# A change to a kernel

A Trainium2 kernel in raw Bass for eight cores. Each change is traced through the code before it is run; then its result is given, and at the end why.

## The reference

~~~python
import jax, jax.numpy as jnp
from jax import lax
import numpy as np
D_MODEL = 1024
BATCH = 16
SEQ = 2048
DEPTH = 2
N_MIXERS = 2
N_HGRN_LAYERS = (DEPTH + N_MIXERS - 1) // N_MIXERS
N_CONV_LAYERS = DEPTH // N_MIXERS
MEM_LEN = 256
HGRN_HEADS = 8
HGRN_DIM = D_MODEL // HGRN_HEADS
HGRN_CHUNK = 64
CONV_WIDTH = 31
XATTN_HEADS = 4
XATTN_DIM = D_MODEL // XATTN_HEADS
D_FF = 2816
RMS_EPS = 1e-6
LN_EPS = 1e-5
kernel_name = "hgrn2_conformer_conv_interleaved_macaron_memxattn"
def rms_norm(x, g):
    xf = x.astype(jnp.float32)
    y = xf * lax.rsqrt(jnp.mean(xf * xf, axis=-1, keepdims=True) + RMS_EPS)
    return (y * g.astype(jnp.float32)).astype(x.dtype)
def layer_norm(x, g, b):
    xf = x.astype(jnp.float32)
    mu = jnp.mean(xf, axis=-1, keepdims=True)
    var = jnp.mean(jnp.square(xf - mu), axis=-1, keepdims=True)
    y = (xf - mu) * lax.rsqrt(var + LN_EPS)
    return (y * g.astype(jnp.float32) + b.astype(jnp.float32)).astype(x.dtype)
def swiglu_ffn(h, w_in, w_out):
    gate, up = jnp.split(h @ w_in, 2, axis=-1)
    return (jax.nn.silu(gate) * up) @ w_out
def hgrn2_mixer(h, w_in, head_norm, w_out, lb):
    B, S, D = h.shape
    n_chunks = S // HGRN_CHUNK
    f32 = jnp.float32
    q, f, i, g = jnp.split(h @ w_in, 4, axis=-1)
    q = jax.nn.silu(q.astype(f32))
    ff = f.astype(f32)
    lbf = lb.astype(f32)
    log_forget = jnp.log(lbf + (1.0 - lbf) * jax.nn.sigmoid(ff))
    k = (1.0 - lbf) * jax.nn.sigmoid(-ff)
    v = i.astype(f32)
    def to_chunks(t):
        return t.reshape(B, n_chunks, HGRN_CHUNK, HGRN_HEADS, HGRN_DIM).transpose(1, 0, 3, 2, 4)
    causal = jnp.tril(jnp.ones((HGRN_CHUNK, HGRN_CHUNK), dtype=bool))
    def chunk_step(state, inp):
        qb, kb, vb, gb = inp
        G = jnp.cumsum(gb, axis=2)
        o_inter = jnp.einsum('bhtk,bhkv->bhtv', qb * jnp.exp(G), state)
        diff = G[:, :, :, None, :] - G[:, :, None, :, :]
        decay = jnp.exp(jnp.where(causal[None, None, :, :, None], diff, -jnp.inf))
        scores = jnp.einsum('bhtk,bhsk,bhtsk->bhts', qb, kb, decay)
        o_intra = jnp.einsum('bhts,bhsv->bhtv', scores, vb)
        G_last = G[:, :, -1:, :]
        k_dec = kb * jnp.exp(G_last - G)
        new_state = state * jnp.exp(G_last[:, :, 0, :, None]) + jnp.einsum('bhsk,bhsv->bhkv', k_dec, vb)
        return new_state, o_inter + o_intra
    state0 = jnp.zeros((B, HGRN_HEADS, HGRN_DIM, HGRN_DIM), f32)
    _, o = lax.scan(chunk_step, state0, (to_chunks(q), to_chunks(k), to_chunks(v), to_chunks(log_forget)))
    o = o.transpose(1, 0, 3, 2, 4).reshape(B, S, HGRN_HEADS, HGRN_DIM).astype(h.dtype)
    o = rms_norm(o, head_norm.reshape(HGRN_HEADS, HGRN_DIM)).reshape(B, S, D)
    o = o * jax.nn.silu(g)
    return o @ w_out
def conformer_conv_mixer(h, w_in, b_in, dw, dw_b, ln_g, ln_b, w_out, b_out):
    D = h.shape[-1]
    a, gate = jnp.split(h @ w_in + b_in, 2, axis=-1)
    u = a * jax.nn.sigmoid(gate)
    u = lax.conv_general_dilated(
        u, dw.astype(u.dtype)[:, None, :], window_strides=(1,),
        padding=[(CONV_WIDTH - 1, 0)],
        dimension_numbers=('NWC', 'WIO', 'NWC'), feature_group_count=D) + dw_b
    u = jax.nn.silu(layer_norm(u, ln_g, ln_b))
    return u @ w_out + b_out
def memory_cross_attention(h, mem_n, wq, wkv, wo):
    B, S, D = h.shape
    q = (h @ wq).reshape(B, S, XATTN_HEADS, XATTN_DIM)
    k, v = jnp.split(mem_n @ wkv, 2, axis=-1)
    k = k.reshape(B, MEM_LEN, XATTN_HEADS, XATTN_DIM)
    v = v.reshape(B, MEM_LEN, XATTN_HEADS, XATTN_DIM)
    s = jnp.einsum('bshd,bmhd->bhsm', q, k).astype(jnp.float32) * (XATTN_DIM ** -0.5)
    p = jax.nn.softmax(s, axis=-1).astype(v.dtype)
    o = jnp.einsum('bhsm,bmhd->bshd', p, v).reshape(B, S, D)
    return o @ wo
def setup_inputs(seed: int = 0) -> dict:
    key = jax.random.key(seed)
    ks = iter(jax.random.split(key, 40))
    D, F, L = D_MODEL, D_FF, DEPTH
    nA, nB = N_HGRN_LAYERS, N_CONV_LAYERS
    def w(shape, fan_in):
        return jax.random.normal(next(ks), shape, jnp.float32) * (fan_in ** -0.5)
    def gain(shape):
        return 1.0 + 0.02 * jax.random.normal(next(ks), shape, jnp.float32)
    def bias(shape):
        return 0.02 * jax.random.normal(next(ks), shape, jnp.float32)
    return {
        "x": jax.random.normal(next(ks), (BATCH, SEQ, D), jnp.float32),
        "mem": jax.random.normal(next(ks), (BATCH, MEM_LEN, D), jnp.float32),
        "ffn1_norm": gain((L, D)),
        "ffn1_w_in": w((L, D, 2 * F), D),
        "ffn1_w_out": w((L, F, D), F),
        "mix_norm": gain((L, D)),
        "hgrn_w_in": w((nA, D, 4 * D), D),
        "hgrn_head_norm": gain((nA, D)),
        "hgrn_w_out": w((nA, D, D), D),
        "hgrn_lb_logits": 0.1 * jax.random.normal(next(ks), (nA + 1, D), jnp.float32),
        "conv_w_in": w((nB, D, 2 * D), D),
        "conv_b_in": bias((nB, 2 * D)),
        "conv_dw": w((nB, CONV_WIDTH, D), CONV_WIDTH),
        "conv_dw_b": bias((nB, D)),
        "conv_ln_g": gain((nB, D)),
        "conv_ln_b": bias((nB, D)),
        "conv_w_out": w((nB, D, D), D),
        "conv_b_out": bias((nB, D)),
        "xattn_norm": gain((L, D)),
        "xattn_wq": w((L, D, D), D),
        "xattn_wkv": w((L, D, 2 * D), D),
        "xattn_wo": w((L, D, D), D),
        "ffn2_norm": gain((L, D)),
        "ffn2_w_in": w((L, D, 2 * F), D),
        "ffn2_w_out": w((L, F, D), F),
        "mem_norm": gain((D,)),
        "final_norm": gain((D,)),
    }
def reference(x, mem, ffn1_norm, ffn1_w_in, ffn1_w_out, mix_norm,
              hgrn_w_in, hgrn_head_norm, hgrn_w_out, hgrn_lb_logits,
              conv_w_in, conv_b_in, conv_dw, conv_dw_b, conv_ln_g, conv_ln_b, conv_w_out, conv_b_out,
              xattn_norm, xattn_wq, xattn_wkv, xattn_wo,
              ffn2_norm, ffn2_w_in, ffn2_w_out, mem_norm, final_norm):
    mem_n = rms_norm(mem, mem_norm)
    lower_bounds = jnp.cumsum(jax.nn.softmax(hgrn_lb_logits.astype(jnp.float32), axis=0), axis=0)
    h = x
    for layer in range(DEPTH):
        h = h + 0.5 * swiglu_ffn(rms_norm(h, ffn1_norm[layer]), ffn1_w_in[layer], ffn1_w_out[layer])
        hn = rms_norm(h, mix_norm[layer])
        j = layer // N_MIXERS
        if layer % N_MIXERS == 0:
            mixed = hgrn2_mixer(hn, hgrn_w_in[j], hgrn_head_norm[j], hgrn_w_out[j], lower_bounds[j])
        else:
            mixed = conformer_conv_mixer(hn, conv_w_in[j], conv_b_in[j], conv_dw[j], conv_dw_b[j],
                                         conv_ln_g[j], conv_ln_b[j], conv_w_out[j], conv_b_out[j])
        h = h + mixed.astype(h.dtype)
        h = h + memory_cross_attention(rms_norm(h, xattn_norm[layer]), mem_n,
                                       xattn_wq[layer], xattn_wkv[layer], xattn_wo[layer])
        h = h + 0.5 * swiglu_ffn(rms_norm(h, ffn2_norm[layer]), ffn2_w_in[layer], ffn2_w_out[layer])
    return rms_norm(h, final_norm)
~~~

## The kernel

This version passes the check below. Parts that the changes do not touch are left out, as marked.

~~~python
import numpy as np
import concourse.bass as bass
import concourse.mybir as mybir
from concourse.bass_utils import run_bass_kernel_spmd
F32 = mybir.dt.float32
BF16 = mybir.dt.bfloat16
AF = mybir.ActivationFunctionType
ALU = mybir.AluOpType
D = 1024
KC = 8
FF = 2816
FC = 22
# ... lines 13 to 19 left out
SILU = "silu_and_others"
# ... lines 21 to 29 left out
        self.lo = lo
class Prog:
# ... lines 32 to 50 left out
    def op(self, eng, fn, reads=(), writes=(), dma=False, d=None, nbytes=0, tbl=None, part=False, after=(), brk=False):
        idx = len(self.ops)
        deps = set(after)
        bank = None
        for k in reads:
            w = self.last_w.get(k)
            if w is not None:
                deps.add(w)
            if k[0] == "ps":
                bank = k[1]
                self.bank_ops.setdefault(bank, []).append(idx)
        for k in writes:
            w = self.last_w.get(k)
            if w is not None:
                deps.add(w)
            deps.update(self.readers.get(k, ()))
            if k[0] == "ps":
                bank = k[1]
                self.bank_ops.setdefault(bank, []).append(idx)
        deps.discard(idx)
        if d is None:
            d = {"pe": 216.0, "act": 600.0, "dve": 710.0, "pool": 1270.0, "sp": 60.0}[eng]
            if dma and eng == "pool":
                d = 950.0
        self.ops.append(dict(eng=eng, fn=fn, deps=deps, dma=dma, signal=False, d=d, bank=bank, nbytes=nbytes, tbl=tbl, part=part, brk=brk))
        for k in reads:
            self.readers.setdefault(k, set()).add(idx)
        for k in writes:
            self.last_w[k] = idx
            self.readers[k] = set()
        return idx
# ... lines 82 to 260 left out
    def emit(self, sems, dma_sems):
# ... lines 262 to 297 left out
        half = len(dma_sems) // 2
# ... lines 299 to 318 left out
        def run(eng_name, eng):
            waited = {}
            for i in order[eng_name]:
# ... lines 322 to 339 left out
                ins = o["fn"](eng)
# ... lines 341 to 352 left out
class ABuf:
    def __init__(self, arena, off_bytes, n, dtype):
        esz = 4 if dtype == F32 else 2
        assert off_bytes % 4 == 0
        nb = n * esz
        assert nb % 4 == 0
# ... lines 359 to 362 left out
        self.ap = a if dtype == F32 else a.bitcast(BF16)
        assert tuple(self.ap.shape) == (128, n), (self.ap.shape, n)
    def keys(self, lo=0, hi=None):
        hi = self.n if hi is None else hi
        b0 = self.off + lo * self.esz
        b1 = self.off + hi * self.esz
        return [("pg", i) for i in range(b0 // PG, (b1 - 1) // PG + 1)]
class Carver:
# ... lines 371 to 377 left out
    def take(self, n, dtype):
        esz = 4 if dtype == F32 else 2
        nb = (n * esz + PG - 1) // PG * PG
        assert self.off + nb <= self.nbytes, ("arena overflow", self.off, nb, self.nbytes)
        b = ABuf(self.arena, self.off, n, dtype)
        self.off += nb
        return b
def build(T=2048, NSEQ=2, stages=None, dump=None):
    NT = T // 128
    NB = T // 512
    ALL = ["ffn1_0", "mix_0", "xattn_0", "ffn2_0", "ffn1_1", "mix_1", "xattn_1", "ffn2_1", "final"]
    stages = ALL if stages is None else stages
    nc = bass.Bass("TRN2", target_bir_lowering=False)
    def din(name, shape):
        return nc.dram_tensor(name, list(shape), F32, kind="ExternalInput").ap()
    x_d = din("x", [NSEQ, T, D])
    mem_d = din("mem", [NSEQ, MEM, D])
    ffn_norm_d = [din("ffn1_norm", [2, D]), din("ffn2_norm", [2, D])]
    ffn_win_d = [din("ffn1_w_in", [2, FC, 128, 2048]), din("ffn2_w_in", [2, FC, 128, 2048])]
    ffn_wout_d = [din("ffn1_w_out", [2, FC, 128, D]), din("ffn2_w_out", [2, FC, 128, D])]
    mix_norm_d = din("mix_norm", [2, D])
    hg_win_d = din("hgrn_w_in", [KC, 128, 4 * KC * 128])
# ... lines 400 to 406 stand in the diff
    xa_wq_d = din("xattn_wq", [2, 2, 128, KC * 512])
    xa_wkv_d = din("xattn_wkv", [2, 4, 128, KC * 512])
    xa_wo_d = din("xattn_wo", [2, 2, 128, KC * 512])
    mem_norm_d = din("mem_norm", [D])
    fin_norm_d = din("final_norm", [D])
    y_d = nc.dram_tensor("y", [NSEQ, T, D], F32, kind="ExternalOutput").ap()
    dbg_d = nc.dram_tensor("dbg", [128, 8, 512], F32, kind="ExternalOutput").ap() if dump is not None else None
    HNT_B = KC * T * 2
    ARENA_B = HNT_B + 92 * 1024
    from contextlib import ExitStack
    es = ExitStack()
    with es:
        def sb(name, shape, dt):
            return es.enter_context(nc.sbuf_tensor(name, list(shape), dt))
        h = sb("h", [128, NT, D], F32)
        arena = sb("arena", [128, ARENA_B // 4], F32)
# ... lines 423 to 426 left out
        ones = sb("ones", [128, 128], BF16)
        maskT = sb("maskT", [128, 128], BF16)
        stat = sb("stat", [128, 3, 32], F32)
        vecs = sb("vecs", [128, 16, 8], F32)
# ... lines 431 to 434 left out
        ps = es.enter_context(nc.psum_tensor("ps", [128, 8, 512], F32))
# ... lines 436 to 438 left out
        P = Prog()
        CV = Carver(arena, ARENA_B)
        CV.base = HNT_B
        hnT_buf = ABuf(arena, 0, KC * T, BF16)
        hnT = hnT_buf.ap.rearrange("p (c t) -> p c t", t=T)
        identf_b = ABuf(arena, ARENA_B - 16384, 128, F32)
        onesf_b = ABuf(arena, ARENA_B - 16384 + 512, 128, F32)
        identf, onesf = identf_b.ap, onesf_b.ap
        memt_buf = ABuf(arena, ARENA_B - 8192, 2 * D, F32)
        memt = memt_buf.ap.rearrange("p (t d) -> p t d", d=D)
        V_L0, V_L1, V_HN, V_BA, V_BG, V_DWB, V_LNG, V_LNB, V_LB, V_NHO, V_MID, V_LHO = range(12)
        def psk(b):
            return [("ps", b)]
        def psb(b):
            return ps[:, b.i, :]
        def psb16(b):
            return ps[:, b.i, :].bitcast(BF16)
        def load_x_tile(sq, tt, after=()):
            return P.op("sp", lambda e: e.dma_start(out=h[:, tt, :], in_=x_d[sq, tt * 128:(tt + 1) * 128, :]), writes=[("h", tt)], dma=True, nbytes=1 << 19, after=after)
# ... lines 458 to 461 left out
        P.op("pool", lambda e: e.tensor_copy(out=ones[:], in_=onesf[:]), reads=onesf_b.keys(), writes=["ones"], d=280)
# ... lines 463 to 466 left out
        def load_gain(slot, src, after=()):
# ... lines 468 to 476 left out
        def norm_stats(src_tile_ap, col, rkeys):
            P.op("act", lambda e: e.activation(out=junk[:], in_=src_tile_ap, func=AF.Square, accum_out=stat[:, 0, col:col + 1]), reads=rkeys, writes=[("ss", col), "junk"], d=1250)
        def rstd_of(c0, n, key):
            P.op("pool", lambda e: e.tensor_scalar(out=stat[:, 1, c0:c0 + n], in0=stat[:, 0, c0:c0 + n], scalar1=1.0 / D, scalar2=RMS_EPS, op0=ALU.mult, op1=ALU.add), reads=[("ss", c) for c in range(c0, c0 + n)], writes=[("sd", key)], d=200)
            P.op("pool", lambda e: e.tensor_tensor(out=stat[:, 2, c0:c0 + n], in0=stat[:, 1, c0:c0 + n], in1=mhalf[:, 0:n], op=ALU.pow), reads=[("sd", key), "mhalf"], writes=[("rstd", key)], d=800)
        def begin_norm(gain_src, after=()):
# ... lines 483 to 492 left out
        def norm_block(blk, g, skip_rstd=False):
            if not skip_rstd:
                block_rstd(blk)
            for tt in range(blk * 4, blk * 4 + 4):
# ... lines 497 to 504 left out
                if eng == "act":
                    fn = lambda e, tt=tt, b=b: e.activation(out=hnT[:, :, tt * 128:(tt + 1) * 128], in_=psb16(b).rearrange("p (c t) -> p c t", t=128), func=AF.Copy)
                else:
                    fn = lambda e, tt=tt, b=b: e.tensor_copy(out=hnT[:, :, tt * 128:(tt + 1) * 128], in_=psb16(b).rearrange("p (c t) -> p c t", t=128))
# ... lines 509 to 524 left out
        def wload(dst_ap, src_ap, wkeys, after=()):
            return P.op("pool", lambda e: e.dma_start(out=dst_ap, in_=src_ap), writes=wkeys, dma=True, nbytes=int(np.prod(dst_ap.shape)) * 4, after=after)
# ... lines 527 to 592 left out
        def emit_ffn(which, layer, hook, F=None):
# ... lines 594 to 605 left out
            def add(bank, s, o):
# ... lines 607 to 709 left out
        def emit_xattn(layer, hook):
# ... lines 711 to 722 left out
            rB = [CV.take(512, F32) for _ in range(2)]
# ... lines 724 to 735 left out
            for i in range(4):
                wv = wkv[i % 2].ap.rearrange("p (k n) -> p k n", n=512)
                if i < 2:
                    for c4 in range(4):
                        b = P.bank()
                        for k in range(KC):
                            P.op("pe", lambda e, b=b, k=k, c4=c4, wv=wv: e.matmul(ps[:, b.i, 0:MEM], lhsT=wv[:, k, c4 * 128:(c4 + 1) * 128], rhs=memnT[:, k, :], start=(k == 0), stop=(k == KC - 1)),
                                 reads=wkv[i % 2].keys() + ["memnT"], writes=psk(b), d=110)
                        P.op("act", lambda e, b=b, c=i * 4 + c4: e.activation(out=kTv[:, c, :], in_=ps[:, b.i, 0:MEM], func=AF.Copy, scale=float(256 ** -0.5)), reads=psk(b), writes=kT.keys())
                else:
                    for mt in range(2):
                        b = P.bank()
                        for k in range(KC):
                            P.op("pe", lambda e, b=b, k=k, mt=mt, wv=wv: e.matmul(psb(b), lhsT=memnT[:, k, mt * 128:(mt + 1) * 128], rhs=wv[:, k, :], start=(k == 0), stop=(k == KC - 1)),
                                 reads=wkv[i % 2].keys() + ["memnT"], writes=psk(b))
                        P.op("dve", lambda e, b=b, mt=mt, i=i: e.tensor_copy(out=vv[:, mt, (i - 2) * 512:(i - 1) * 512], in_=psb(b)), reads=psk(b), writes=vsb.keys())
                if i + 2 < 4:
                    load_kvblk(i + 2)
            for hf in range(2):
                wload(wov[:, hf], wo_d[hf].rearrange("p (k n) -> p k n", n=512), wo.keys(hf * KC * 512, (hf + 1) * KC * 512))
            xi = [0]
            def qproj(blk):
                for c in range(KC):
                    b = P.bank()
                    for k in range(KC):
                        P.op("pe", lambda e, b=b, k=k, c=c: e.matmul(psb(b), lhsT=wqv[:, c // 4, k, (c % 4) * 128:(c % 4 + 1) * 128], rhs=hnT[:, k, blk * 512:(blk + 1) * 512], start=(k == 0), stop=(k == KC - 1)),
                             reads=wq.keys() + hnT_keys(blk), writes=psk(b))
                    if c % 2 == 0:
                        P.op("act", lambda e, b=b, c=c: e.activation(out=qTv[:, c, :], in_=psb(b), func=AF.Copy), reads=psk(b), writes=qT.keys(c * 512, (c + 1) * 512))
                    else:
                        P.op("dve", lambda e, b=b, c=c: e.tensor_copy(out=qTv[:, c, :], in_=psb(b)), reads=psk(b), writes=qT.keys(c * 512, (c + 1) * 512))
            def woproj(blk):
                for t4 in range(4):
                    tt = blk * 4 + t4
                    for half in range(2):
                        b = P.bank()
                        for c in range(KC):
                            P.op("pe", lambda e, b=b, c=c, t4=t4, half=half: e.matmul(psb(b), lhsT=oTv[:, c, t4 * 128:(t4 + 1) * 128], rhs=wov[:, half, c, :], start=(c == 0), stop=(c == KC - 1)),
                                 reads=oT.keys() + wo.keys(), writes=psk(b))
                        add_to_h(tt, half, b)
            pend_hook = [None]
            qproj(0)
            for blk in range(NB):
                def scores(hh, xs):
                    ev = expT[xs].ap.rearrange("p (t n) -> p t n", n=512)
                    for mt in range(2):
                        b = P.bank()
                        for j in range(2):
                            c = 2 * hh + j
                            P.op("pe", lambda e, b=b, j=j, c=c, mt=mt: e.matmul(psb(b), lhsT=kTv[:, c, mt * 128:(mt + 1) * 128], rhs=qTv[:, c, :], start=(j == 0), stop=(j == 1)),
                                 reads=kT.keys() + qT.keys(c * 512, (c + 1) * 512), writes=psk(b))
                        P.op("act", lambda e, b=b, mt=mt, ev=ev: e.activation(out=ev[:, mt, :], in_=psb(b), func=AF.Exp), reads=psk(b), writes=expT[xs].keys(mt * 512, (mt + 1) * 512), tbl=LNEXP)
                def attend(hh, xs):
                    ev = expT[xs].ap.rearrange("p (t n) -> p t n", n=512)
                    bd = P.bank()
                    for mt in range(2):
                        P.op("pe", lambda e, bd=bd, mt=mt, ev=ev: e.matmul(psb(bd), lhsT=ones[:], rhs=ev[:, mt, :], start=(mt == 0), stop=(mt == 1)),
                             reads=expT[xs].keys() + ["ones"], writes=psk(bd))
                    P.op("act", lambda e, bd=bd, xs=xs: e.activation(out=rB[xs].ap, in_=psb(bd), func=AF.Ln), reads=psk(bd), writes=rB[xs].keys(), tbl=LNEXP)
                    P.op("act", lambda e, xs=xs: e.activation(out=rB[xs].ap, in_=rB[xs].ap, func=AF.Exp, scale=-1.0), reads=rB[xs].keys(), writes=rB[xs].keys(), tbl=LNEXP)
                    for j in range(2):
                        c = 2 * hh + j
                        b = P.bank()
                        for mt in range(2):
                            P.op("pe", lambda e, b=b, c=c, mt=mt, ev=ev: e.matmul(psb(b), lhsT=vv[:, mt, c * 128:(c + 1) * 128], rhs=ev[:, mt, :], start=(mt == 0), stop=(mt == 1)),
                                 reads=vsb.keys() + expT[xs].keys(), writes=psk(b))
                        P.op("dve", lambda e, b=b, c=c, xs=xs: e.tensor_tensor(out=oTv[:, c, :], in0=psb(b), in1=rB[xs].ap, op=ALU.mult), reads=psk(b) + rB[xs].keys(), writes=oT.keys(c * 512, (c + 1) * 512))
                scores(0, 0)
                for hh in range(4):
                    if hh + 1 < 4:
                        scores(hh + 1, (hh + 1) % 2)
                    attend(hh, hh % 2)
                if blk + 1 < NB:
                    qproj(blk + 1)
                if pend_hook[0] is not None:
                    hook(pend_hook[0])
                    pend_hook[0] = None
                woproj(blk)
                if hasattr(hook, "pre"):
                    hook.pre(blk)
                pend_hook[0] = blk
# ... lines 817 to 860 stand in the diff
            gslot[0] += 1
            load_gain(g, cv_bout_d[0])
            def bout_add(tt):
# ... lines 864 to 889 stand in the diff
                    for (bb, a) in ((bg, 1), (ba, 0)):
                        for k in range(KC):
                            P.op("pe", lambda e, bb=bb, a=a, k=k, blk=blk: e.matmul(psb(bb), lhsT=v[:, a, k, :], rhs=hnT[:, k, blk * 512:(blk + 1) * 512], start=(k == 0), stop=(k == KC - 1)),
                                 reads=wi[c % 2].keys() + hnT_keys(blk), writes=psk(bb))
                    s = us[(c * NB + blk) % 3]
# ... lines 895 to 919 stand in the diff
                    step = NBK if NB == 1 else NBK // 2
                    for h0 in range(0, NBK, step):
                        P.op("dve", lambda e, h0=h0: e.transpose(out=u2[c].ap[:, h0 * 32:(h0 + step) * 32].rearrange("p (b n) -> p b n", n=32), in_=src()[:, h0:h0 + step, :]),
                             reads=psk(b), writes=u2[c].keys(h0 * 32, (h0 + step) * 32), d=33.4 * step + 160)
                else:
                    for blk in range(NB):
                        for a in range(2):
# ... lines 927 to 939 stand in the diff
                glu(c)
                for tt in range(c * NT // KC, (c + 1) * NT // KC):
                    bout_add(tt)
# ... lines 943 to 955 stand in the diff
            P.op("dve", lambda e: e.scalar_tensor_tensor(out=lnv.ap[0:NP_, :], in0=ps[0:NP_, bq.i, :], scalar=1.0 / D, in1=lnv.ap[0:NP_, :], op0=ALU.mult, op1=ALU.subtract), reads=psk(bq) + lnv.keys(), writes=lnv.keys())
            P.op("act", lambda e: e.activation(out=lnv.ap[0:NP_, :], in_=lnv.ap[0:NP_, :], func=AF.Ln, bias=LN_EPS), reads=lnv.keys(), writes=lnv.keys(), tbl=LNEXP)
            P.op("act", lambda e: e.activation(out=lnv.ap[0:NP_, :], in_=lnv.ap[0:NP_, :], func=AF.Exp, scale=-0.5), reads=lnv.keys(), writes=lnv.keys(), tbl=LNEXP)
            def outp(blk):
                o = blk % 2
                rows = slice(32 * blk, 32 * (blk + 1))
                bm = P.bank()
# ... lines 963 to 983 stand in the diff
                outp(blk)
                if blk > 0:
                    hook(blk - 1)
            hook(NB - 1)
        def emit_hgrn(hook, mid=None):
            CV.reset()
            HG = 4
            wi = [CV.take(KC * 512, BF16) for _ in range(2)]
            wo = [CV.take(D, BF16) for _ in range(HG)]
            ogT = [[CV.take(512, BF16) for _ in range(NB)] for _ in range(HG)]
            SQ, TH, LF, G, W, rsB = [[CV.take(512, F32) for _ in range(2)] for _ in range(6)]
            gs, qg, kg, vt, scT, kgt, Sb, sqo = [[CV.take(512, BF16) for _ in range(2)] for _ in range(8)]
            rmask = CV.take(512, F32)
            P.op("pool", lambda e: e.memset(rmask.ap, 1.0), writes=rmask.keys(), d=500)
            P.op("pool", lambda e: e.memset(rmask.ap.rearrange("p (c t) -> p c t", t=128)[:, :, 0:1], 0.0), reads=rmask.keys(), writes=rmask.keys(), d=100)
            def load_head(hd):
                s = hd % 2
                v = wi[s].ap.rearrange("p (a k n) -> p a k n", a=4, n=128)
                for a in (1, 0, 3, 2):
                    wload(v[:, a], hg_win_d[hd][:, a * KC * 128:(a + 1) * KC * 128].rearrange("p (k n) -> p k n", n=128), wi[s].keys(a * KC * 128, (a + 1) * KC * 128))
            def load_wo(hd):
                wload(wo[hd % HG].ap, hg_wout_d[0][hd * 128:(hd + 1) * 128, :], wo[hd % HG].keys())
            def ch(buf):
                return buf.ap.rearrange("p (t n) -> p t n", n=128)
            def proj(i, hd, blk):
# ... lines 1009 to 1011 left out
                def grp(a):
                    bb = P.bank()
                    for k in range(KC):
                        P.op("pe", lambda e, bb=bb, a=a, k=k: e.matmul(psb(bb), lhsT=v[:, a, k, :], rhs=hnT[:, k, blk * 512:(blk + 1) * 512], start=(k == 0), stop=(k == KC - 1)),
                             reads=wi[s].keys(a * KC * 128, (a + 1) * KC * 128) + hnT_keys(blk), writes=psk(bb))
                    return bb
                bf = grp(1)
                P.op("act", lambda e: e.activation(out=TH[u].ap, in_=psb(bf), func=AF.Tanh, scale=-0.5), reads=psk(bf), writes=TH[u].keys(), tbl=SILU)
                bq = grp(0)
                P.op("act", lambda e: e.activation(out=SQ[u].ap, in_=psb(bq), func=AF.Silu), reads=psk(bq), writes=SQ[u].keys(), tbl=SILU)
                bgt = grp(3)
                P.op("act", lambda e: e.activation(out=gs[u].ap, in_=psb(bgt), func=AF.Silu), reads=psk(bgt), writes=gs[u].keys(), tbl=SILU)
                bv = P.bank()
                for t4 in range(4):
                    for k in range(KC):
                        P.op("pe", lambda e, t4=t4, k=k: e.matmul(ps[:, bv.i, t4 * 128:(t4 + 1) * 128], lhsT=hnT[:, k, blk * 512 + t4 * 128:blk * 512 + (t4 + 1) * 128], rhs=v[:, 2, k, :], start=(k == 0), stop=(k == KC - 1)),
                             reads=wi[s].keys(2 * KC * 128, 3 * KC * 128) + hnT_keys(blk), writes=psk(bv), d=61)
                P.op("dve", lambda e: e.tensor_copy(out=vt[u].ap, in_=psb(bv)), reads=psk(bv), writes=vt[u].keys())
                P.op("act", lambda e: e.activation(out=LF[u].ap, in_=TH[u].ap, func=AF.Ln, scale=vecs[:, V_NHO, hd:hd + 1], bias=vecs[:, V_MID, hd:hd + 1]), reads=TH[u].keys() + [("vec", V_NHO), ("vec", V_MID)], writes=LF[u].keys(), tbl=LNEXP, d=800)
                P.op("dve", lambda e: e.tensor_tensor_scan(out=G[u].ap, data0=rmask.ap, data1=LF[u].ap, initial=0.0, op0=ALU.mult, op1=ALU.add), reads=LF[u].keys() + rmask.keys(), writes=G[u].keys(), d=1260)
                P.op("act", lambda e: e.activation(out=LF[u].ap, in_=G[u].ap, func=AF.Exp), reads=G[u].keys(), writes=LF[u].keys(), tbl=LNEXP)
                P.op("act", lambda e: e.activation(out=G[u].ap, in_=G[u].ap, func=AF.Exp, scale=-1.0, bias=vecs[:, V_LHO, hd:hd + 1]), reads=G[u].keys() + [("vec", V_LHO)], writes=G[u].keys(), tbl=LNEXP, d=690)
                P.op("pool", lambda e: e.tensor_tensor(out=qg[u].ap, in0=SQ[u].ap, in1=LF[u].ap, op=ALU.mult), reads=SQ[u].keys() + LF[u].keys(), writes=qg[u].keys())
                P.op("dve", lambda e: e.scalar_tensor_tensor(out=kg[u].ap, in0=TH[u].ap, scalar=1.0, in1=G[u].ap, op0=ALU.add, op1=ALU.mult), reads=TH[u].keys() + G[u].keys(), writes=kg[u].keys(), d=820)
                P.op("pool", lambda e: e.tensor_copy(out=egl[:, i % 4, :], in_=LF[u].ap[:, 127::128]), reads=LF[u].keys(), writes=[("egl", i % 4)], d=200)
            def rec(i, hd, blk):
                u = i % 2
                bkt = P.bank()
                for c in range(4):
                    cs = slice(c * 128, (c + 1) * 128)
                    P.op("pe", lambda e, cs=cs: e.transpose(out=psb16(bkt)[:, cs], in_=kg[u].ap[:, cs], identity=ident[:]), reads=kg[u].keys() + ["ident"], writes=psk(bkt), d=61)
                P.op("act", lambda e: e.activation(out=kgt[u].ap, in_=psb16(bkt)[:, 0:512], func=AF.Copy), reads=psk(bkt), writes=kgt[u].keys())
                bsc = P.bank()
                for c in range(4):
                    cs = slice(c * 128, (c + 1) * 128)
                    P.op("pe", lambda e, cs=cs: e.matmul(ps[:, bsc.i, cs], lhsT=kg[u].ap[:, cs], rhs=qg[u].ap[:, cs], start=True, stop=True), reads=kg[u].keys() + qg[u].keys(), writes=psk(bsc), d=61)
                P.op("dve", lambda e: e.tensor_tensor(out=ch(scT[u]), in0=ps[:, bsc.i, :].rearrange("p (t n) -> p t n", n=128), in1=maskT[:, None, :].to_broadcast([128, 4, 128]), op=ALU.mult), reads=psk(bsc) + ["maskT"], writes=scT[u].keys())
                bds = P.bank()
                for c in range(4):
                    cs = slice(c * 128, (c + 1) * 128)
                    P.op("pe", lambda e, c=c, cs=cs: e.matmul(ps[:, bds.i, cs], lhsT=kgt[u].ap[:, cs], rhs=ch(vt[u])[:, c, :], start=True, stop=True), reads=kgt[u].keys() + vt[u].keys(), writes=psk(bds), d=61)
                for c in range(4):
                    cs = slice(c * 128, (c + 1) * 128)
                    if blk == 0 and c == 0:
                        P.op("dve", lambda e, c=c, cs=cs: e.tensor_copy(out=ch(W[u])[:, c, :], in_=ps[:, bds.i, cs]), reads=psk(bds), writes=W[u].keys(0, 128), d=290)
# ... lines 1057 to 1071 left out
                bs = P.bank()
# ... lines 1073 to 1136 left out
        P.op("sp", lambda e: e.dma_start(out=vecs[:, 0:8, :], in_=vec_d.rearrange("p (v c) -> p v c", c=8)), writes=[("vec", v) for v in range(8)], dma=True, nbytes=1 << 15, after=(w2,) if early else ())
        P.op("dve", lambda e: e.tensor_tensor(out=vecs[:, V_LB, :], in0=vecs[:, V_L0, :], in1=vecs[:, V_L1, :], op=ALU.subtract), reads=[("vec", V_L0), ("vec", V_L1)], writes=[("vec", V_LB)])
        P.op("act", lambda e: e.activation(out=vecs[:, V_LB, :], in_=vecs[:, V_LB, :], func=AF.Sigmoid), reads=[("vec", V_LB)], writes=[("vec", V_LB)], tbl=SIGM)
        P.op("dve", lambda e: e.tensor_scalar(out=vecs[:, V_NHO, :], in0=vecs[:, V_LB, :], scalar1=0.5, scalar2=-0.5, op0=ALU.mult, op1=ALU.add), reads=[("vec", V_LB)], writes=[("vec", V_NHO)], d=100)
        P.op("dve", lambda e: e.tensor_scalar(out=vecs[:, V_MID, :], in0=vecs[:, V_LB, :], scalar1=0.5, scalar2=0.5, op0=ALU.mult, op1=ALU.add), reads=[("vec", V_LB)], writes=[("vec", V_MID)], d=100)
        P.op("act", lambda e: e.activation(out=vecs[:, V_LHO, :], in_=vecs[:, V_NHO, :], func=AF.Ln, scale=-1.0), reads=[("vec", V_NHO)], writes=[("vec", V_LHO)], tbl=LNEXP, d=200)
        for sq_i in range(NSEQ):
# ... lines 1144 to 1167 left out
            if not seq_stages:
                hk = tail_hook_factory()
                for blk in range(NB):
                    hk(blk)
            else:
                g0 = g_first if early and sq_i == 0 else begin_norm(seq_stages[0][0])
                for blk in range(NB):
                    norm_block(blk, g0)
                for i, (gsrc, emit_fn) in enumerate(seq_stages):
                    if i + 1 < len(seq_stages):
# ... lines 1178 to 1181 left out
                        def hk_pre(blk, pre_done=pre_done):
                            block_rstd(blk)
                            pre_done.add(blk)
# ... lines 1185 to 1197 left out
            run("dve", e)
        @block.gpsimd
        def _(e):
            run("pool", e)
        @block.tensor
        def _(e):
            run("pe", e)
        build.stats = P.stats
    return nc
_PASS = ["mem", "ffn1_norm", "ffn2_norm", "mix_norm", "hgrn_w_out", "conv_b_out", "xattn_norm", "mem_norm", "final_norm"]
def conv_toeplitz(dw):
    pad = np.concatenate([dw, np.zeros((1, D), dw.dtype)], axis=0)
    s = np.arange(32)[:, None]
    t = np.arange(32)[None, :]
# ... lines 1212 to 1219 stand in the diff
    a["conv_w_in"] = np.ascontiguousarray(w.transpose(3, 1, 2, 0, 4)).reshape(KC, 128, 2 * KC * 128)
    w = np.asarray(inputs["conv_w_out"], dtype=np.float32)[0].reshape(KC, 128, 2, 512)
    a["conv_w_out"] = np.ascontiguousarray(w.transpose(2, 1, 0, 3)).reshape(2, 128, KC * 512)
    for f in ("ffn1", "ffn2"):
        w = np.asarray(inputs[f + "_w_in"], dtype=np.float32).reshape(2, 2, 4, 128, 2, FC, 128)
        w = w.transpose(0, 5, 3, 4, 1, 2, 6).reshape(2, FC, 128, 4, 512)
        a[f + "_w_in"] = np.ascontiguousarray(w[:, :, :, (0, 1, 3, 2)]).reshape(2, FC, 128, 2048)
        a[f + "_w_out"] = np.ascontiguousarray(np.asarray(inputs[f + "_w_out"], dtype=np.float32)).reshape(2, FC, 128, D)
    w = np.asarray(inputs["hgrn_w_in"], dtype=np.float32)[0].reshape(KC, 128, 4, KC, 128)
    a["hgrn_w_in"] = np.ascontiguousarray(w.transpose(3, 1, 2, 0, 4)).reshape(KC, 128, 4 * KC * 128)
    for n, m in (("xattn_wq", 2), ("xattn_wkv", 4), ("xattn_wo", 2)):
        w = np.asarray(inputs[n], dtype=np.float32).reshape(2, KC, 128, m, 512)
        a[n] = np.ascontiguousarray(w.transpose(0, 3, 2, 1, 4)).reshape(2, m, 128, KC * 512)
    v = [inputs["hgrn_lb_logits"][0], inputs["hgrn_lb_logits"][1], inputs["hgrn_head_norm"][0], inputs["conv_b_in"][0][:D],
         inputs["conv_b_in"][0][D:], inputs["conv_dw_b"][0], inputs["conv_ln_g"][0], inputs["conv_ln_b"][0]]
    v = np.stack([np.asarray(q, dtype=np.float32).reshape(KC, 128) for q in v])
    a["vecs_in"] = np.ascontiguousarray(v.transpose(2, 0, 1)).reshape(128, 64)
    a["conv_tp"] = conv_toeplitz(np.asarray(inputs["conv_dw"], dtype=np.float32)[0])
    return a
def kernel(**inputs):
    arrs = host_inputs(inputs)
    B, T, _ = arrs["x"].shape
    nseq = B // N_CORES
    nc = build(T=T, NSEQ=nseq)
    in_maps = []
    for c in range(N_CORES):
        m = dict(arrs)
        m["x"] = np.ascontiguousarray(arrs["x"][c * nseq:(c + 1) * nseq])
        m["mem"] = np.ascontiguousarray(arrs["mem"][c * nseq:(c + 1) * nseq])
        in_maps.append(m)
    res = run_bass_kernel_spmd(nc, in_maps, core_ids=list(range(N_CORES)))
    return np.concatenate([r["y"] for r in res.results], axis=0).astype(np.float32)
~~~

## The check

Each version is built for the chip and then run in the instruction-level simulator with its race detector on. The run must end, and the outputs must be finite and agree with the reference within bounds. A version can fail by a data race, a semaphore race, a deadlock, NaN or inf, wrong values, a read of memory that it has not written, or a refusal by the build. The simulator fills memory that was never written with NaN and refuses most reads of bytes that still belong to an earlier tile.

## Change 1, to the kernel above

~~~diff
--- before.py
+++ after.py
@@ -400,7 +400,7 @@
     vec_d = din("vecs_in", [128, 64])
     hg_wout_d = din("hgrn_w_out", [1, D, D])
     cv_win_d = din("conv_w_in", [KC, 128, 2 * KC * 128])
-    cv_tp_d = din("conv_tp", [2 * KC, 128, 16 * 2 * 32])
+    cv_tp_d = din("conv_tp", [4 * KC, 128, 8 * 2 * 128])
     cv_wout_d = din("conv_w_out", [2, 128, KC * 512])
     cv_bout_d = din("conv_b_out", [1, D])
     xa_norm_d = din("xattn_norm", [2, D])
@@ -817,44 +817,44 @@
             hook(pend_hook[0])
         def emit_conv(hook):
             NBK = T // 32
-            W0 = HNT_B
-            NW = 5
-            U2 = W0
-            UP = U2 + NW * 8192
-            EX = UP + 4 * 4352
-            CP = EX + 16384
-            US = CP + 4096
-            WI = US + 3072
-            SB = WI + 8192
-            assert SB + 4096 <= ARENA_B
+            RL = NBK + 2
+            NW = 7
+            UPB = 4352
+            WI = HNT_B
+            US = WI + 8192
+            UP0 = US + 3072
+            UP1 = UP0 + UPB
+            EX = UP1 + UPB
+            NEX = 3
+            SB = EX + NEX * 4096
+            U2 = SB + 4096
+            assert U2 + NW * 8192 <= ARENA_B
             def at(pos, n, dt):
                 return ABuf(arena, pos, n, dt)
-            uP = [at(UP + i * 4352, (NBK + 1) * 32, BF16) for i in range(4)]
-            ex = [at(EX + i * 8192, 16 * 2 * 128, BF16) for i in range(2)]
-            cp = [at(CP + i * 2048, 16 * 2 * 32, BF16) for i in range(2)]
+            uP = [at(p, 32 * RL, BF16) for p in (UP0, UP1)]
+            ex = [at(EX + i * 4096, 8 * 2 * 128, BF16) for i in range(NEX)]
             us = [at(US + i * 1024, 512, BF16) for i in range(3)]
             wi = [at(WI + i * 4096, 2 * KC * 128, BF16) for i in range(2)]
-            u2b = [at(SB + i * 1024, 512, BF16) for i in range(2)]
-            sq = [at(SB + 2048 + i * 1024, 512, BF16) for i in range(2)]
-            wout = [at(WI, KC * 512, BF16), at(UP + 4352, KC * 512, BF16)]
-            yT = [at(EX + i * 8192, KC * 512, BF16) for i in range(2)]
-            rstdB = [at(UP + 3 * 4352 + i * 2048, 512, F32) for i in range(2)]
-            nrm = [at(CP, 512, F32), at(CP + 2048, 512, F32), at(US, 512, F32)]
+            sb4 = [at(SB + i * 1024, 512, BF16) for i in range(4)]
+            wout = [at(WI, KC * 512, BF16), at(US, KC * 512, BF16)]
+            def yTv(o, c, lo, hi):
+                r, b0 = 4 + c // 2, o * (T // 2) * (NB // 4) + c % 2 * 512
+                return hnT[:, r, b0 + lo:b0 + hi], hnT_buf.keys(r * T + b0 + lo, r * T + b0 + hi)
             lnm = at(SB, 512, F32)
             lnv = at(SB + 2048, 512, F32)
             u2 = [at(U2 + c * 8192, T, F32) for c in range(NW)]
             hF = ABuf(arena, 0, KC * T // 2, F32)
             hFv = hF.ap.rearrange("p (c t) -> p c t", t=T // 2)
+            def hv(r, blk):
+                return hFv[:, r:r + 2, blk * 256:(blk + 1) * 256], [k for q in (r, r + 1) for k in hF.keys(q * T // 2 + blk * 256, q * T // 2 + (blk + 1) * 256)]
             def u2v(c, blk):
                 if c < NW:
                     return u2[c].ap[:, blk * 512:(blk + 1) * 512].rearrange("p (a n) -> p a n", n=256)
-                r = 2 * (c - NW)
-                return hFv[:, r:r + 2, blk * 256:(blk + 1) * 256]
+                return hv(2 * (c - NW), blk)[0]
             def u2k(c, blk):
                 if c < NW:
                     return u2[c].keys(blk * 512, (blk + 1) * 512)
-                r = 2 * (c - NW)
-                return [k for q in (r, r + 1) for k in hF.keys(q * T // 2 + blk * 256, q * T // 2 + (blk + 1) * 256)]
+                return hv(2 * (c - NW), blk)[1]
             def pair(ap):
                 return ap.rearrange("p (a n) -> p a n", n=256)
             g = gslot[0] % 2
@@ -864,26 +864,19 @@
                 P.op("pool", lambda e: e.tensor_tensor(out=h[:, tt, :], in0=h[:, tt, :], in1=gB[:, g, :], op=ALU.add), reads=[("h", tt), ("gB", g)], writes=[("h", tt)], d=2360)
             def load_wi(c):
                 wload(wi[c % 2].ap, cv_win_d[c], wi[c % 2].keys())
-            def load_cp(i):
-                wload(cp[i % 2].ap, cv_tp_d[i], cp[i % 2].keys())
-            def expand(i):
-                s = i % 2
-                ev = ex[s].ap.rearrange("p (m n) -> p m n", n=128)
-                cv = cp[s].ap.rearrange("p (m n) -> p m n", n=32)
-                for q in range(4):
-                    qs = slice(q * 32, (q + 1) * 32)
-                    P.op("dve", lambda e, qs=qs: e.tensor_copy(out=ev[qs, :, qs], in_=cv[qs, :, :]), reads=cp[s].keys(), writes=ex[s].keys(), d=400)
+            def load_ex(n):
+                if n < 4 * KC:
+                    wload(ex[n % NEX].ap, cv_tp_d[n], ex[n % NEX].keys())
             load_wi(0)
             load_wi(1)
-            load_cp(0)
-            load_cp(1)
-            for s in range(2):
-                P.op("pool", lambda e, s=s: e.memset(ex[s].ap.bitcast(F32), 0.0), writes=ex[s].keys(), d=2000)
-            for i in range(4):
-                P.op("pool", lambda e, i=i: e.memset(uP[i].ap[:, 0:32], 0.0), writes=uP[i].keys(0, 32), d=80)
+            for n in range(NEX):
+                load_ex(n)
+            for i in range(2):
+                P.op("pool", lambda e, i=i: e.memset(uP[i].ap.rearrange("p (j b) -> p j b", b=RL)[:, :, 0:1], 0.0), writes=uP[i].keys(), d=130)
             def glu(c):
                 v = wi[c % 2].ap.rearrange("p (a k n) -> p a k n", a=2, n=128)
-                up = uP[c % 4]
+                up = uP[c % 2]
+                upv = up.ap.rearrange("p (j b) -> p b j", b=RL)
                 for blk in range(NB):
                     bg = P.bank()
                     ba = P.bank()
@@ -895,25 +888,22 @@
                     P.op("act", lambda e, bg=bg, s=s: e.activation(out=s.ap, in_=psb(bg), func=AF.Sigmoid, bias=vecs[:, V_BG, c:c + 1]), reads=psk(bg) + [("vec", V_BG)], writes=s.keys(), tbl=SIGM, d=690)
                     P.op("dve", lambda e, ba=ba, s=s: e.scalar_tensor_tensor(out=s.ap, in0=psb(ba), scalar=vecs[:, V_BA, c:c + 1], in1=s.ap, op0=ALU.add, op1=ALU.mult),
                          reads=psk(ba) + s.keys() + [("vec", V_BA)], writes=s.keys(), d=750)
-                    P.op("dve", lambda e, blk=blk, s=s: e.transpose(out=up.ap[:, 32 + blk * 512:32 + (blk + 1) * 512], in_=s.ap),
-                         reads=s.keys(), writes=up.keys(32 + blk * 512, 32 + (blk + 1) * 512), d=710)
+                    P.op("dve", lambda e, blk=blk, s=s: e.transpose(out=upv[:, 1 + blk * 16:1 + (blk + 1) * 16, :], in_=s.ap.rearrange("p (b n) -> p b n", n=32)),
+                         reads=s.keys(), writes=up.keys() + [("upb", c % 2, blk)], d=710)
             bs = P.bank(lo=4)
             bq = P.bank(lo=4)
             def conv(c):
                 b = P.bank(n=4)
-                up = uP[c % 4]
-                for hf in range(2):
-                    i = 2 * c + hf
-                    s = i % 2
-                    expand(i)
-                    if i + 2 < 2 * KC:
-                        load_cp(i + 2)
+                up = uP[c % 2]
+                for qd in range(4):
+                    s = (4 * c + qd) % NEX
                     ev = ex[s].ap.rearrange("p (j w n) -> p j w n", w=2, n=128)
-                    for jj in range(16):
-                        j = hf * 16 + jj
+                    for jj in range(8):
+                        j = qd * 8 + jj
                         for w in range(2):
-                            P.op("pe", lambda e, jj=jj, j=j, w=w, ev=ev: e.matmul(ps[:, b.i + j * NBK // 512, j * NBK % 512:j * NBK % 512 + NBK], lhsT=ev[:, jj, w, :], rhs=up.ap[:, (1 - w) * 32 + j:(1 - w) * 32 + j + (NBK - 1) * 32 + 1:32], start=(w == 0), stop=(w == 1)),
-                                 reads=ex[s].keys() + up.keys(), writes=psk(b), d=62, brk=(jj == 0 and w == 0))
+                            P.op("pe", lambda e, jj=jj, j=j, w=w, ev=ev: e.matmul(ps[:, b.i + j * NBK // 512, j * NBK % 512:j * NBK % 512 + NBK], lhsT=ev[:, jj, w, :], rhs=up.ap[:, j * RL + 1 - w:j * RL + 1 - w + NBK], start=(w == 0), stop=(w == 1)),
+                                 reads=ex[s].keys() + up.keys(), writes=psk(b), d=30, brk=(jj == 0 and w == 0))
+                    load_ex(4 * c + qd + NEX)
                 def src():
                     return ps[:, b.i:b.i + 4, :].rearrange("p a n -> p (a n)")[:, 0:32 * NBK].rearrange("p (j b) -> p b j", b=NBK)
                 if c < NW:
@@ -927,13 +917,12 @@
                             h0 = blk * 16 + a * 8
                             P.op("dve", lambda e, h0=h0, a=a, blk=blk: e.transpose(out=u2v(c, blk)[:, a, :].rearrange("p (b n) -> p b n", n=32), in_=src()[:, h0:h0 + 8, :]),
                                  reads=psk(b), writes=u2k(c, blk), d=400)
-                for blk in range(NB):
-                    d = (c * NB + blk) % 2
-                    P.op("act", lambda e, d=d, blk=blk: e.activation(out=pair(u2b[d].ap), in_=u2v(c, blk), func=AF.Identity, bias=vecs[:, V_DWB, c:c + 1]), reads=u2k(c, blk) + [("vec", V_DWB)], writes=u2b[d].keys(), d=690)
-                    P.op("act", lambda e, d=d, blk=blk: e.activation(out=pair(sq[d].ap), in_=u2v(c, blk), func=AF.Square, bias=vecs[:, V_DWB, c:c + 1]), reads=u2k(c, blk) + [("vec", V_DWB)], writes=sq[d].keys(), d=690)
-                    for bb, sr in ((bs, u2b[d]), (bq, sq[d])):
-                        P.op("pe", lambda e, bb=bb, sr=sr, blk=blk: e.matmul(ps[32 * blk:32 * (blk + 1), bb.i, :], lhsT=ones[:, 0:32], rhs=sr.ap, start=(c == 0), stop=(c == KC - 1)),
-                             reads=sr.keys() + ["ones"], writes=psk(bb))
+                for fn, bb in ((AF.Identity, bs), (AF.Square, bq)):
+                    for blk in range(NB):
+                        P.op("act", lambda e, blk=blk, fn=fn: e.activation(out=pair(sb4[blk].ap), in_=u2v(c, blk), func=fn, bias=vecs[:, V_DWB, c:c + 1]), reads=u2k(c, blk) + [("vec", V_DWB)], writes=sb4[blk].keys(), d=710)
+                    for blk in range(NB):
+                        P.op("pe", lambda e, bb=bb, blk=blk: e.matmul(ps[32 * blk:32 * (blk + 1), bb.i, :], lhsT=ones[:, 0:32], rhs=sb4[blk].ap, start=(c == 0), stop=(c == KC - 1)),
+                             reads=sb4[blk].keys() + ["ones"], writes=psk(bb), d=100)
             def do_glu(c):
                 if 0 < c < KC - 1:
                     load_wi(c + 1)
@@ -943,13 +932,10 @@
             do_glu(0)
             for c in range(1, KC):
                 do_glu(c)
-                if c - 1 < NW:
-                    conv(c - 1)
+                conv(c - 1)
             wload(wout[0].ap, cv_wout_d[0], wout[0].keys())
-            for c in range(min(NW, KC - 1), KC):
-                conv(c)
-                if c == KC - 2:
-                    wload(wout[1].ap, cv_wout_d[1], wout[1].keys())
+            conv(KC - 1)
+            wload(wout[1].ap, cv_wout_d[1], wout[1].keys())
             NP_ = 32 * NB
             P.op("act", lambda e: e.activation(out=lnm.ap[0:NP_, :], in_=ps[0:NP_, bs.i, :], func=AF.Copy, scale=1.0 / D), reads=psk(bs), writes=lnm.keys())
             P.op("dve", lambda e: e.tensor_tensor(out=lnv.ap[0:NP_, :], in0=lnm.ap[0:NP_, :], in1=lnm.ap[0:NP_, :], op=ALU.mult), reads=lnm.keys(), writes=lnv.keys(), d=600)
@@ -963,21 +949,26 @@
                 br = P.bank()
                 for sr, bb in ((lnm, bm), (lnv, br)):
                     P.op("pe", lambda e, sr=sr, bb=bb: e.matmul(psb(bb), lhsT=avg32[rows, :].to_broadcast([32, 128]), rhs=sr.ap[rows, :], start=True, stop=True), reads=sr.keys() + ["avg32"], writes=psk(bb), d=870)
-                P.op("act", lambda e: e.activation(out=rstdB[o].ap, in_=psb(br), func=AF.Copy), reads=psk(br), writes=rstdB[o].keys())
-                yv = yT[o].ap.rearrange("p (c n) -> p c n", n=512)
+                rB, rBk = hv(2, blk)
+                P.op("act", lambda e: e.activation(out=rB, in_=pair(psb(br)), func=AF.Copy), reads=psk(br), writes=rBk)
                 for c in range(KC):
-                    n = nrm[c % 3]
-                    P.op("dve", lambda e, c=c, n=n: e.scalar_tensor_tensor(out=pair(n.ap), in0=u2v(c, blk), scalar=vecs[:, V_DWB, c:c + 1], in1=pair(psb(bm)), op0=ALU.add, op1=ALU.subtract),
-                         reads=u2k(c, blk) + psk(bm) + [("vec", V_DWB)], writes=n.keys(), d=1100)
-                    P.op("pool", lambda e, n=n: e.tensor_tensor(out=n.ap, in0=n.ap, in1=rstdB[o].ap, op=ALU.mult), reads=n.keys() + rstdB[o].keys(), writes=n.keys(), d=1500)
-                    P.op("act", lambda e, c=c, n=n: e.activation(out=yv[:, c, :], in_=n.ap, func=AF.Silu, scale=vecs[:, V_LNG, c:c + 1], bias=vecs[:, V_LNB, c:c + 1]), reads=n.keys() + [("vec", V_LNG), ("vec", V_LNB)], writes=yT[o].keys(c * 512, (c + 1) * 512), tbl=SILU, d=780)
+                    yc, yk = yTv(o, c, 0, 512)
+                    n, nk = u2v(c, blk), u2k(c, blk)
+                    P.op("dve", lambda e, c=c, n=n: e.scalar_tensor_tensor(out=n, in0=n, scalar=vecs[:, V_DWB, c:c + 1], in1=pair(psb(bm)), op0=ALU.add, op1=ALU.subtract),
+                         reads=nk + psk(bm) + [("vec", V_DWB)], writes=nk, d=750)
+                    if blk == 0 and c % 2 == 0:
+                        P.op("dve", lambda e, n=n: e.tensor_tensor(out=n, in0=n, in1=rB, op=ALU.mult), reads=nk + rBk, writes=nk, d=700)
+                    else:
+                        P.op("pool", lambda e, n=n: e.tensor_tensor(out=n, in0=n, in1=rB, op=ALU.mult), reads=nk + rBk, writes=nk, d=1300)
+                    P.op("act", lambda e, c=c, n=n, yc=yc: e.activation(out=pair(yc), in_=n, func=AF.Silu, scale=vecs[:, V_LNG, c:c + 1], bias=vecs[:, V_LNB, c:c + 1]), reads=nk + [("vec", V_LNG), ("vec", V_LNB)], writes=yk, tbl=SILU, d=800)
                 outs = [(t4, half) for t4 in range(4) for half in range(2)]
                 banks = {q: P.bank() for q in outs}
                 steps = [(c, q) for c in range(KC) for q in outs] if blk == 0 else [(c, q) for q in outs for c in range(KC)]
                 for c, (t4, half) in steps:
                     b = banks[(t4, half)]
-                    P.op("pe", lambda e, b=b, c=c, t4=t4, half=half: e.matmul(psb(b), lhsT=yv[:, c, t4 * 128:(t4 + 1) * 128], rhs=wout[half].ap[:, c * 512:(c + 1) * 512], start=(c == 0), stop=(c == KC - 1)),
-                         reads=yT[o].keys(c * 512, (c + 1) * 512) + wout[half].keys(), writes=psk(b))
+                    ya, yk = yTv(o, c, t4 * 128, (t4 + 1) * 128)
+                    P.op("pe", lambda e, b=b, c=c, half=half, ya=ya: e.matmul(psb(b), lhsT=ya, rhs=wout[half].ap[:, c * 512:(c + 1) * 512], start=(c == 0), stop=(c == KC - 1)),
+                         reads=yk + wout[half].keys(), writes=psk(b))
                 for t4, half in outs:
                     add_to_h(blk * 4 + t4, half, banks[(t4, half)])
             for blk in range(NB):
@@ -1212,8 +1203,11 @@
     tap = np.stack([CW - 1 - (t - s), CW - 1 - (t + 32 - s)])
     tap = np.where((tap >= 0) & (tap < CW), tap, CW)
     w = pad[tap]
-    w = w.reshape(2, 32, 32, KC, 4, 2, 16)
-    return np.ascontiguousarray(w.transpose(3, 5, 4, 1, 6, 0, 2)).reshape(2 * KC, 128, 16 * 2 * 32)
+    w = w.reshape(2, 32, 32, KC, 4, 4, 8).transpose(3, 5, 4, 1, 6, 0, 2)
+    e = np.zeros((KC, 4, 4, 32, 8, 2, 4, 32), dw.dtype)
+    for q in range(4):
+        e[:, :, q, :, :, :, q, :] = w[:, :, q]
+    return e.reshape(4 * KC, 128, 8 * 2 * 128)
 def host_inputs(inputs):
     a = {k: np.ascontiguousarray(np.asarray(inputs[k], dtype=np.float32)) for k in ["x"] + _PASS}
     w = np.asarray(inputs["conv_w_in"], dtype=np.float32)[0].reshape(KC, 128, 2, KC, 128)
~~~

### Trace

1. The diff in order.
 - `conv_tp` becomes [32, 128, 2048], already expanded on the host.
 - The `emit_conv` arena map is new: `RL`, `NW = 7`, two `uP`, three `ex`, four `sb4`. `wout[1]` moves to `US`. `yTv` places yT in rows 4..7 of `hnT`. `hv` names row pairs of `hF`.
 - `cp` and `expand` go and `load_ex` arrives. The zero column of `uP` becomes strided.
 - `glu` transposes into a j-major `uP`. `conv` reads unit-step runs in four quarters.
 - The statistics run Identity first, then Square, through `sb4`.
 - The loop runs `conv(c-1)` for every c, and the `wout` loads move.
 - `outp` normalizes in place, holds rstd in rows 2,3 of `hF`, and yT in `hnT`.
 - `conv_toeplitz` builds block diagonals.

2. Space for T=2048, NB=4, NBK=64. `HNT_B` = 32768 and `ARENA_B` = 126976. WI 32768, US 40960, UP0 44032, UP1 48384, EX 52736, SB 52736+12288 = 65024, U2 69120. The end is 69120+57344 = 126464, which is 512 below the limit. `uP` takes 32*66*2 = 4224 of 4352 bytes. It fits.

3. Does the host layout match the reader? After the transpose, w has axes (KC, qd, q, s, jj, w, t). `e[:, :, q, :, :, :, q, :]` and `w[:, :, q]` both have shape (8,4,32,8,2,32). Entry n = 4c+qd reshapes to 128 partitions (q,s) by (jj,w,(q,t)), which `ev` reads as j, w, n=128. The off-diagonal blocks are host zeros, so removing the `ex` memset leaves nothing unwritten. The load casts fp32 to bf16 on the pool queue, which the Trainium skill's DMA page requires for a cast.

4. Is every element of `uP` that is read also written? The memset covers b=0 for all 32 j. The transpose of block 0 writes b=1..16, block 1 writes 17..32, and block 3 writes 49..64. The matmul for w=0 reads j*66+1..j*66+64, and w=1 reads j*66..j*66+63. For j=31 the last index is 2110 of 2112. Column b=65 is never read. The current and previous blocks match the two tap sets. This closes.

5. Reuse of `uP` and `ex`. glu(1) writes uP[1], then conv(0) reads uP[0]. glu(2) writes uP[0] after conv(0), with `up.keys()` as writes, so the readers are dependencies. For `ex`, quarter n uses slot n%3 and `load_ex(n+3)` follows its matmuls into the same slot. The last quarter is n=31, and the guard `n < 4 * KC` stops further loads. At c=7 the slots are 28%3=1, 2, 0, 1. Both close by keys.

6. Statistics. Identity fills sb4[0..3], four matmuls read them into bank `bs`, then Square overwrites them with the readers as dependencies and goes to `bq`. Each blk writes its own 32-partition quadrant, so its start flag clears only that quadrant, as the PSUM page states. `lnm` covers sb4[0,1] and `lnv` sb4[2,3]. Both carry page keys, and the last matmuls precede them. This closes.

7. The `wout` buffers. `wout[0]` occupies WI after glu(7) is emitted. `wout[1]` spans 40960..49152, over US, UP0 and the first 768 bytes of UP1. It is loaded after conv(7), the last reader of uP[1]. This closes.

8. u2 for c=7 lies in rows 0,1 of `hF`, columns blk*256 in fp32, that is bytes blk*1024 of each 4096-byte row. conv(7) follows glu(7), the last reader of the old `hnT`. `hv(2, blk)` is rows 2,3 at the same column bytes. A row of `hF` and a row of `hnT` are both 4096 bytes, so yT in rows 4..7 is disjoint from both. The mixer's own data does not collide.

9. In-place operands. `n` is [128,2,256], as are `rB` and `pair(psb(bm))`. The DVE op has one PSUM input, and the pool op has only SBUF operands. `pair(yc)` is a 512-element run of bf16. All are legal.

10. Who else writes `hnT` while `outp` runs? The loop is `outp(blk)`, `if blk > 0: hook(blk - 1)`, then `hook(NB - 1)`. `norm_block(blk)` writes `hnT[:, :, tt * 128:(tt + 1) * 128]` for tt = 4blk..4blk+3. That is all eight rows, columns blk*512..blk*512+511. The hook body is partly left out, but `hk_pre` runs `block_rstd` and fills `pre_done` for a later norm with `skip_rstd`. The next stage, xattn, opens with `qproj(0)` and makes no norm of its own among its printed lines.

11. Columns of yT: b0 = o*1024*1 + c%2*512 with `o = blk % 2`.
 - outp(0), o=0: rows 4..7, columns 0..1023.
 - outp(1), o=1: columns 1024..2047.
 - hook(0): the new normalized block 0 goes to rows 0..7, columns 0..511.
 - outp(2), o=0: yT again at rows 4..7, columns 0..1023. Even c (0,2,4,6) lands in columns 0..511 of rows 4,5,6,7.
 - hook(1): columns 512..1023 are rewritten after outp(2).
 - outp(3), o=1: columns 1024..2047; hook(2) and hook(3) then rewrite them.

12. Is block 0 repaired after outp(2)? hook(0) ran once and is not called again. Block 1 is written by hook(1) after outp(2) and survives, and so do blocks 2 and 3. Block 0 keeps conv activations of block 2 in channels 512..1023. `yk` comes from `hnT_buf.keys`, so the accesses are ordered in program order: it is not a race, but the stored bytes are the wrong ones. In the kernel before the change, yT was at EX, outside `hnT`, and the rows of `hF` held only data at the column of their own blk, dead before its hook.

13. Effect. `qproj(0)` of xattn layer 1 multiplies the damaged half of the channels by wq for tokens 0..511. q becomes finite but wrong, the attention weights change, and the error reaches h, ffn2 and the output. Nothing makes NaN, since yT is a finite silu output. The size relative to the bounds is uncertain, because attention over 256 memory rows is a modest part of h and only a quarter of the tokens is hit.

14. Forecast: no build fault, unwritten read or unordered access shows up in the places traced. The overwrite of normalized block 0 by yT of block 2 is met on every schedule if the hook writes `hnT` when called, as its `norm_block` and the old column layout indicate. Wrong values are the expected result. The remaining doubt is the left-out hook lines and the width of the bounds.

Verdict before the run: it gives wrong values (chance of passing: 20 in 100).

### Result

The version gave wrong values.

~~~text
output 0 (16, 2048, 1024): relative error 2.833e-02 (under 2e-2 is asked for); farthest at (11, 350, 491): 2.076716661453247 for 1.573319911956787
~~~

## Trying a fix

Step 12 found this: its overwritten block 0 is tokens 0..511, and the farthest element, (11, 350, 491), is at token 350, with relative error 2.833e-02 against 2e-2. `o = blk % 2` must keep yT off every block whose hook has already run.

~~~diff
--- before.py
+++ after.py
@@ -944,5 +944,5 @@
             P.op("act", lambda e: e.activation(out=lnv.ap[0:NP_, :], in_=lnv.ap[0:NP_, :], func=AF.Exp, scale=-0.5), reads=lnv.keys(), writes=lnv.keys(), tbl=LNEXP)
             def outp(blk):
-                o = blk % 2
+                o = int(blk != 1)
                 rows = slice(32 * blk, 32 * (blk + 1))
                 bm = P.bank()
~~~

`outp(1)` puts yT in columns 0..1023 before `hook(0)`; the other three calls use 1024..2047, whose hooks run after `outp(3)`. No normalized block is overwritten any more. `outp(2)` and `outp(3)` now share columns, and their page keys order that reuse. Rows 0..3 and the space total stay as they were. What remains is a smaller numeric slip hidden by this one, or a new schedule clash among banks, which looks unlikely. Chance of passing: 90 in 100.

The patched version passed the check.

The pass bears out the cause, and the patch cures the fault; the patched version was not run on a chip. yT of `outp(0)`, `outp(2)` and `outp(3)` now shares one column range, so the alternation between `outp(2)` and `outp(3)` is given up, and the writes of `hook(0)` to `hnT`, which came after `outp(1)` in program order before too, now have to wait for the reads of yT by `outp(1)`. The rest of the change stands.

## Why change 1 failed

The deciding rule comes from the code: a normalized block must stay intact from its hook to its reader. The calls run outp(0), outp(1), hook(0), outp(2), hook(1), outp(3), hook(2), hook(3), so yT of outp(blk), in rows 4..7, may use the columns of block blk - 1 and later ones. Before the change, yT stood outside `hnT`. The page keys keep the wrong program order, so a chip would be wrong too (not run).

The trace in hindsight. The forecast was right, and so was the cause. Steps 11 and 12 decided it. Step 10 is false in "opens with `qproj(0)`": the printed `for i in range(4)` loop of key and value projections comes first. It reads `memnT`, not `hnT`, so the finding stands. Steps 10 and 12 rested on left-out hook lines for the claim that the hook writes `hnT`; the pass of the patched version, which only moves yT's columns, supports it. The doubt in step 13 about the bounds is settled by the failing run. No second fault showed.

To carry over. When scratch moves into a buffer that a pipelined hook refills block by block, list every scratch write and hook call in program order over all blocks, and check that no scratch write lands on a block that is already refilled and still to be read.
